# A change to a kernel

A Trainium2 kernel in raw Bass for eight cores. Each change is traced through the code before it is run; then its result is given, and at the end why.

## The inputs

From the reference program:

~~~python
D_MODEL = 1024
BATCH = 8
SEQ = 2048
DEPTH = 1
DEC_BATCH = 128
DEC_SEQ = 8
PAST_LEN = 8192
WINDOW = 128
A_HEADS = 8
A_KV_HEADS = 2
A_HEAD_DIM = 64
A_GROUP = A_HEADS // A_KV_HEADS
B_HEADS = 4
B_KEY_DIM = 128
B_VAL_DIM = 128
CONV_W = 4
DN_CHUNK = 64
CONV_DIM = B_HEADS * (2 * B_KEY_DIM + B_VAL_DIM)
D_FF = 2816
EPS = 1e-6
IN_SIZES = (A_HEADS * A_HEAD_DIM, A_KV_HEADS * A_HEAD_DIM, A_KV_HEADS * A_HEAD_DIM,
            CONV_DIM, B_HEADS * B_VAL_DIM, B_HEADS, B_HEADS, D_MODEL, D_MODEL)
IN_DIM = sum(IN_SIZES)
def setup_inputs(seed: int = 0) -> dict:
    key = jax.random.key(seed)
    ks = iter(jax.random.split(key, 32))
    def nrm(shape, scale=1.0):
        return scale * jax.random.normal(next(ks), shape, jnp.float32)
    def gain(n):
        return 1.0 + 0.02 * nrm((DEPTH, n))
    win_buf = min(WINDOW, PAST_LEN)
    dt = jnp.exp(jax.random.uniform(next(ks), (DEPTH, B_HEADS), jnp.float32, math.log(1e-3), math.log(1e-1)))
    return {
        'x_prompt': nrm((BATCH, SEQ, D_MODEL)),
        'x_sample': nrm((DEC_BATCH, DEC_SEQ, D_MODEL)),
        'cache_swa_k': nrm((DEPTH, DEC_BATCH, win_buf, A_KV_HEADS, A_HEAD_DIM)),
        'cache_swa_v': nrm((DEPTH, DEC_BATCH, win_buf, A_KV_HEADS, A_HEAD_DIM)),
        'state_conv': nrm((DEPTH, DEC_BATCH, CONV_W - 1, CONV_DIM)),
        'state_delta': nrm((DEPTH, DEC_BATCH, B_HEADS, B_KEY_DIM, B_VAL_DIM), 0.1),
        'ffn1_norm_pre': gain(D_MODEL),
        'ffn1_norm_post': gain(D_MODEL),
        'ffn1_w_up': nrm((DEPTH, D_MODEL, 2 * D_FF), D_MODEL ** -0.5),
        'ffn1_w_down': nrm((DEPTH, D_FF, D_MODEL), D_FF ** -0.5),
        'mix_norm_pre': gain(D_MODEL),
        'mix_norm_post': gain(D_MODEL),
        'w_in': nrm((DEPTH, D_MODEL, IN_DIM), D_MODEL ** -0.5),
        'attn_sinks': nrm((DEPTH, A_HEADS)),
        'conv_w': nrm((DEPTH, CONV_W, CONV_DIM), CONV_W ** -0.5),
        'dn_a_log': jnp.log(jax.random.uniform(next(ks), (DEPTH, B_HEADS), jnp.float32, 1.0, 16.0)),
        'dn_dt_bias': jnp.log(jnp.expm1(dt)),
        'dn_out_norm': gain(B_VAL_DIM),
        'w_branch_a': nrm((DEPTH, A_HEADS * A_HEAD_DIM, D_MODEL), (A_HEADS * A_HEAD_DIM) ** -0.5),
        'w_branch_b': nrm((DEPTH, B_HEADS * B_VAL_DIM, D_MODEL), (B_HEADS * B_VAL_DIM) ** -0.5),
        'w_out': nrm((DEPTH, D_MODEL, D_MODEL), D_MODEL ** -0.5),
        'ffn2_norm_pre': gain(D_MODEL),
        'ffn2_norm_post': gain(D_MODEL),
        'ffn2_w_up': nrm((DEPTH, D_MODEL, 2 * D_FF), D_MODEL ** -0.5),
        'ffn2_w_down': nrm((DEPTH, D_FF, D_MODEL), D_FF ** -0.5),
    }
~~~

## The kernel

This version passes the check below. Parts that the changes do not touch are left out, as marked.

~~~python
import numpy as np
import concourse.bass as bass
import concourse.mybir as mybir
from concourse.bass_utils import run_bass_kernel_spmd
F32 = mybir.dt.float32
BF16 = mybir.dt.bfloat16
AF = mybir.ActivationFunctionType
ALU = mybir.AluOpType
AX = mybir.AxisListType
D = 1024
DFF = 2816
NCORE = 8
EPS = 1e-6
NEG = -1e30
CF_NAMES = ['ident', 'ones', 'U_p', 'SL_p', 'U_s', 'SL_s']
CB_NAMES = ['ident', 'ones', 'negid', 'alpha', 'MB_p', 'm_prev', 'm_cur', 'm_prev0', 'm_cur0']
CS_NAMES = ['MB_s', 'BM', 'ms00', 'ms01', 'ms10', 'ms11', 'ms20', 'ms21', 'ms30', 'ms31']
CF = {n: i for i, n in enumerate(CF_NAMES)}
CB = {n: i for i, n in enumerate(CB_NAMES)}
CS = {n: i for i, n in enumerate(CS_NAMES)}
# ... lines 21 to 31 left out
    def by(self, *key):
        assert self.counted.get(key, self.value + self.step) == self.value + self.step, key
        self.value += self.step
        self.counted[key] = self.value
        return self.sem, self.step
    def at(self, *key):
        assert key in self.counted or not self.all_counted, (self.sem.name, key)
        return self.sem, self.counted.get(key, self.step)
# ... lines 40 to 45 left out
    def wait_ge(self, sem, value):
        if self.known.get(sem.name, 0) < value:
            self.known[sem.name] = value
            self.e.wait_ge(sem, value)
# ... lines 50 to 52 left out
        self.at = at
# ... lines 54 to 62 left out
def make_consts():
# ... lines 64 to 73 left out
    cf = np.stack([np.asarray(c[n], np.float32) for n in CF_NAMES], axis=1)
# ... lines 75 to 96 left out
    return [np.ascontiguousarray(a) for a in (cf, cb, cs)]
# ... lines 98 to 105 left out
def bank(k, b, n=512):
# ... lines 107 to 111 left out
def C(k, n):
    return k.cf[:, CF[n], :]
# ... lines 114 to 119 left out
def declare(nc, counted):
    k = Shared()
    k.nc, k.sig = nc, {}
# ... lines 123 to 127 left out
    k.cache_k, k.cache_v = din('cache_k', [16, 128, 128]), din('cache_v', [16, 128, 128])
    k.st_conv, k.st_delta = din('st_conv', [48, 1536]), din('st_delta', [16, 4, 128, 128])
    k.cf_d, k.cb_d = din('cf_in', [128, len(CF_NAMES), 128]), din('cb_in', [128, len(CB_NAMES), 128])
    k.cs_d = din('cs_in', [128, len(CS_NAMES), 128])
# ... lines 132 to 134 left out
    k.w_down = [din('w_down1', [128, 22, D]), din('w_down2', [128, 22, D])]
# ... lines 136 to 140 left out
    k.nk_s, k.nv_s = dout('nk_s', [16, 128, 128]), dout('nv_s', [16, 128, 128])
# ... lines 142 to 150 left out
    k.cf, k.cb = r.put('cf', [len(CF_NAMES), 128], F32), r.put('cb', [len(CB_NAMES), 128], BF16)
# ... lines 152 to 156 left out
    k.wup, k.wdn = r.put('wup', [22, 2, 8, 128], BF16), r.put('wdn', [22, D], BF16)
# ... lines 158 to 191 left out
    k.S, k.tmpS = r.put('S', [4, 128], F32), r.put('tmpS', [4, 128], F32)
# ... lines 193 to 212 left out
    k.nmax, k.rden, k.Obf = r.put('nmax', [8], F32), r.put('rden', [8], F32), r.put('Obf', [512], BF16)
    k.oast = r.put('oast', [2, 4, 128], BF16)
    k.obst = r.put('obst', [2, 4, 128], BF16)
    k.cvout, k.kvout = r.put('cvout', [1536], F32), r.put('kvout', [256], F32)
    last = r.at
    r = Region(nc, sam, W + 135168)
    k.cvd, k.qr, k.rdS = r.put('cvd', [16, 2, 128], BF16), r.put('qr', [4, 128], BF16), r.put('rdS', [512], F32)
    r = Region(nc, last, end)
    k.ck, k.kcT, k.vdup = r.put('ck', [16, 128], BF16), r.put('kcT', [16, 128], BF16), r.put('vdup', [2, 128], BF16)
    r = Region(nc, last, end)
    k.qz = r.put('qz', [16, 128], BF16)
    r = Region(nc, sam, W + 135168)
    k.scraw = r.put('scraw', [1536], F32)
    r = Region(nc, sam, W + 135168)
    k.Sst, k.Ssb = r.put('Sst', [16, 128], F32), r.put('Ssb', [16, 128], BF16)
    r = Region(nc, last, end)
    k.Zk, k.kdm = r.put('Zk', [16 * 136], BF16), r.put('kdm', [16, 128], BF16)
    r = Region(nc, W, pend)
    k.wgate, k.wbr = r.put('wgate', [16, 8, 128], BF16), r.put('wbr', [16, 4, 128], BF16)
    k.wo = r.put('wo', [8, D], BF16)
    r = Region(nc, W + 90112, W + 135168)
    k.hC = [r.put('hC%d' % i, [4, 8, 128], BF16) for i in range(2)]
    k.oaC = [r.put('oaC%d' % i, [4, 4, 128], BF16) for i in range(2)]
    k.obC = [r.put('obC%d' % i, [4, 4, 128], BF16) for i in range(2)]
    r = Region(nc, fence, end)
    k.mT = [r.put('mT%d' % i, [8, 512], BF16) for i in range(2)]
    k.sga = [r.put('sga%d' % i, [512], F32) for i in range(2)]
    k.sgb = [r.put('sgb%d' % i, [512], F32) for i in range(2)]
# ... lines 241 to 247 stand in the diff
        for i in range(2):
            sig('%s%d' % (name, i), 16)
    for j in range(11):
        sig('wup_in%d' % j, 16)
    for j in range(4):
        sig('wdn_in%d' % j, 16)
        sig('wfm_in%d' % j, 16)
        sig('wmrg_in%d' % j, 16)
    for name in (
            'small_exp', 'sq', 'root', 'sg', 'ssq2', 'pe_free', 'stc', 'silu', 'l2ln', 'rn', 'soft_a', 'd2s', 'eg', 'kdsc', 'nt',
            'pt', 'xs', 'sbf', 'osq', 'oln', 'orn', 'p_exp', 'ptA', 'oa', 'kct', 'sgate',
            'negA', 'sinks', 'recip', 'hb', 'hT', 'actT', 'r_sum', 'post', 'soft_v', 'spec', 'sct', 'conv_s', 'conv', 'kqv', 'nn',
            'qkd', 'kdec', 'pw', 'yw', 'vnew', 'tmps', 's_new', 'oz', 'nmax', 'ptD', 'rden', 'onorm', 'oaS', 'mm', 'state',
            'zero', 'x_add', 'hist_in', 'hist_out', 'sqb', 'ug', 'd2b', 'd2i', 'y0', 'qd', 'kde', 'sqq', 'ob', 'kz', 'vz', 'qz',
            'cvz', 'ssb', 'zk', 'kdm', 'mT',
            'tr', 'g_mm', 'u_mm', 'out_mm', 'dense', 'sct_tr', 'l2_mm', 'dec_mm', 'gq', 'dn_tr', 'lvl_mm', 'scan_mm', 'att_mm',
            'gate_mm'):
        sig(name)
    return k
def weave(*lists):
    out = [((i + 0.5) / len(x), n, v) for n, x in enumerate(lists) for i, v in enumerate(x)]
    return [v for _, _, v in sorted(out, key=lambda y: y[:2])]
def next_tiles(groups, gi, i):
    if gi + 1 >= len(groups):
        return []
    n, m = len(groups[gi]), len(groups[gi + 1])
    base = sum(len(g) for g in groups[:gi + 1])
    return [base + j for j in range(m) if j * n // m == i]
def first(groups, gi):
    return sum(len(g) for g in groups[:gi])
def proj_units(gi):
# ... lines 279 to 284 left out
    for i, t in enumerate(MIX_GROUPS[gi]):
# ... lines 286 to 291 left out
def mixer_plan():
    plan = proj_units(0)
    plan.insert(6, ('mtr',))
    sample = ['dec', 'ck', 'kkt', 'a0', 'ntr', 'b0', 'l1', 'c0', 'l2', 'a1', 'l3', 'b1', 'l4', 'c1', 'l5', 'l6', 'yl', 'ss0', 'ss1', 'ss2',
# ... lines 296 to 298 left out
    for gi in range(2, 5):
# ... lines 300 to 325 left out
    gi = 0 if d == 0 else 1 + (d - 1) // 4
# ... lines 327 to 336 left out
def pe_norm_transposes(q, k, w, places):
    S = k.sig
    for j, n in enumerate(places):
        q.wait_ge(*S['hb'].at(w, n))
        if j == 0 and n > 0:
            q.wait_ge(*S['hT'].at(w, n - 1))
        if j >= 2:
            q.wait_ge(*S['hT'].at(w, places[j - 2]))
        pe_transpose(q, k, w, n, j % 2, k.hb[:, n % 2, :])
def up_order(w, gi):
    return (list(range(16, 22)) + list(range(16))) if w == 2 and gi == 0 else list(range(22))
def pe_ffn(q, k, w):
    e, S = q.e, k.sig
    for gi, tiles in enumerate(FFN_GROUPS):
# ... lines 351 to 353 left out
        for i, j in enumerate(up_order(w, gi)):
# ... lines 355 to 367 left out
            x.then_inc(*S['g_mm'].by(w, gi, i))
# ... lines 369 to 375 left out
        for i in range(nt):
# ... lines 377 to 382 left out
            for hh in range(2):
                for j in range(22):
                    if gi == 0 and i == 0 and hh == 0 and j in (0, 6, 12, 17):
                        q.wait_ge(*S['wdn_in%d' % (0, 6, 12, 17).index(j)].at(w))
                    x = e.matmul(bank(k, b + hh), lhsT=k.actT[:, j, i * 128:(i + 1) * 128], rhs=k.wdn[:, j, hh * 512:(hh + 1) * 512],
                                 start=(j == 0), stop=(j == 21))
                x.then_inc(*S['out_mm'].by(w, n, hh))
            pe_norm_transposes(q, k, w, next_tiles(FFN_GROUPS, gi, i))
# ... lines 391 to 397 left out
    S = k.sig
# ... lines 399 to 404 left out
    e, S = q.e, k.sig
    kind, gi, u = p[0], p[1], p[-1]
# ... lines 407 to 413 left out
        e.matmul(bank(k, b, T), lhsT=Cb(k, 'ones'), rhs=k.sqb[:, 0:T], start=True, stop=True).then_inc(*S['dense'].by(u))
# ... lines 415 to 440 left out
def pe_attention(q, k, d, step):
    e, S = q.e, k.sig
    gi, i, sl = where(d)
    g = int(step[1]) if step != 'od' else 0
    rows = slice(g * 64, (g + 1) * 64)
    if step[0] == 'a':
# ... lines 447 to 475 left out
        else:
            q.wait_ge(*S['qz'].at())
            q.wait_ge(*S['cs_in'].at())
# ... lines 479 to 528 left out
def pe_cache_keys(q, k):
    e, S = q.e, k.sig
    q.wait_ge(*S['ck_in'].at())
    for half in range(2):
        for b8 in range(8):
            x = e.transpose(out=bank16(k, 2 + half)[:, hcol(b8)], in_=k.ck[:, half * 8 + b8, :], identity=Cb(k, 'ident'))
        x.then_inc(*S['att_mm'].by('kc', half))
def pe_prep(q, k, d, step):
    e, S = q.e, k.sig
    gi, i, sl = where(d)
    sfx = '_s' if d == 0 else '_p'
    if step == 'dec':
# ... lines 541 to 546 left out
        if d == 0:
            q.wait_ge(*S['cs_in'].at())
        e.matmul(bank(k, 4), lhsT=C(k, 'SL' + sfx), rhs=flat(k.Ug[:, :, :]), start=True, stop=False)
        mb = Cs(k, 'MB_s') if d == 0 else Cb(k, 'MB_p')
        e.matmul(bank(k, 4), lhsT=Cb(k, 'ident'), rhs=heads(mb), start=False, stop=True).then_inc(*S['dec_mm'].by('e', d))
        e.matmul(bank(k, 5), lhsT=C(k, 'ones'), rhs=flat(k.Ug[:, :, :]), start=True, stop=True).then_inc(*S['dec_mm'].by('g', d))
        e.matmul(bank(k, 6, 4), lhsT=C(k, 'SL' + sfx), rhs=k.gcol[sl][:, i, :], start=True, stop=True).then_inc(*S['dec_mm'].by('k', d))
# ... lines 554 to 595 left out
    e, S = q.e, k.sig
# ... lines 597 to 605 left out
    e, S = q.e, k.sig
    gi, i, sl = where(d)
# ... lines 608 to 641 left out
    e, S = q.e, k.sig
    q.wait_ge(*S['oz'].at(d))
    q.wait_ge(*S['sqq'].at(d))
    e.matmul(bank(k, 7), lhsT=Cb(k, 'ones'), rhs=flat(k.osq[:, :, :]), start=True, stop=False)
    e.matmul(bank(k, 7), lhsT=Cb(k, 'alpha'), rhs=flat(k.sqq[:, :, :]), start=False, stop=True).then_inc(*S['scan_mm'].by('n', d))
def pe_scan_sample(q, k, h):
    e, S = q.e, k.sig
# ... lines 649 to 653 left out
    q.wait_ge(*S['ssb'].at(h))
    q.wait_ge(*S['zk'].at(h))
    e.matmul(k.ps[:, 7, hcol(h)], lhsT=k.KQV[0][:, 0, h, 2, :], rhs=Cb(k, 'negid'), start=True, stop=False)
    for b in range(16):
        x = e.matmul(k.ps[:, 7, hcol(h)], lhsT=zk(k, b), rhs=k.Ssb[:, b, :], start=False, stop=(b == 15))
    x.then_inc(*S['scan_mm'].by('x', 0, h))
    q.wait_ge(*S['xs'].at(0, h))
    e.matmul(k.ps[:, 6, hcol(h)], lhsT=k.WT[:, h, :], rhs=k.Xs[:, h, :], start=True, stop=True).then_inc(*S['scan_mm'].by('v', 0, h))
    q.wait_ge(*S['qd'].at(0))
    for b in range(16):
        cols = slice(8 * b, 8 * b + 8)
        e.matmul(k.ps[:, 7, h * 128 + 8 * b:h * 128 + 8 * b + 8], lhsT=k.Ssb[:, b, :], rhs=k.qd[0][:, h, cols],
                 start=(b == 0), stop=False)
    q.wait_ge(*S['vnew'].at(0, h))
    x = e.matmul(k.ps[:, 7, hcol(h)], lhsT=k.vnew[:, h, :], rhs=k.QKd[0][:, h, :], start=False, stop=True)
    x.then_inc(*S['scan_mm'].by('o', 0, h))
    q.wait_ge(*S['kdm'].at(h))
    if h > 0:
        q.wait_ge(*S['state'].at(h - 1))
    for b in range(16):
        x = e.matmul(k.ps[:, 2 + b // 4, hcol(b % 4)], lhsT=k.kdm[:, b, :], rhs=k.vnew[:, h, :], start=True, stop=True)
    x.then_inc(*S['scan_mm'].by('k', 0, h))
def zk(k, b):
    return k.Zk[:, b * 128:(b + 1) * 128]
UNIT = {}
for _p in PLAN:
    if _p[0] in ('pk', 'pq', 'tm', 'conv', 'pz', 'l2', 'spec'):
        UNIT[_p[:-1]] = _p[-1]
# ... lines 682 to 687 stand in the diff
            ch = half * 6 + c6
            x = q.e.transpose(out=k.ps[:, 2 + half, c6 * 48:(c6 + 1) * 48], in_=k.scraw[0:48, hcol(ch)],
                              identity=C(k, 'ident')[0:48, 0:48])
        x.then_inc(*S['sct_tr'].by(half))
    for p in PLAN:
        if p[0] == 'mtr':
            q.wait_ge(*S['post'].at(0, 16))
            pe_mixer_transpose(q, k, 16, 6)
        elif p[0] == 'D':
            step, d = p[1], p[2]
            if step == 'ck':
                q.wait_ge(*S['sct'].at(1))
                pe_cache_keys(q, k)
            elif step in PREP:
                if d == 0 and step == 'dec':
                    q.wait_ge(*S['hT'].at('m', 16))
                pe_prep(q, k, d, step)
            elif step in ATT:
                if d == 0 and step == 'a0':
                    q.wait_ge(*S['kct'].at(1))
                pe_attention(q, k, d, step)
            elif step[:2] == 'ss':
                pe_scan_sample(q, k, int(step[2]))
            elif d == 0:
                if step == 'sn':
                    pe_scan_norm(q, k, 0)
            else:
                pe_scan(q, k, d, step)
        elif p[0] not in ('silu', 'soft'):
            pe_project(q, k, p)
def pe_merge(q, k):
    e, S = q.e, k.sig
    q.wait_ge(*S['oln'].at(16))
    hu = 0
    for gi, tiles in enumerate(MIX_GROUPS):
        nt, sl = len(tiles), gi % 2
        T = nt * 128
        q.wait_ge(*S['hC_in%d' % sl].at(gi))
        for c8 in range(8):
            if gi == 0:
                q.wait_ge(*S['wmrg_in%d' % (c8 // 2)].at(1))
            for half in range(2):
                b = (hu % 3) * 2
                if hu >= 3:
                    q.wait_ge(*S['mm'].at(hu - 3))
                for c in range(8):
                    x = e.matmul(bank(k, b, T), lhsT=k.wgate[:, 2 * c8 + half, c, :], rhs=k.hC[sl][:, 0:nt, c, :],
                                 start=(c == 0), stop=(c == 7))
                x.then_inc(*S['gate_mm'].by('g', hu))
                if c8 == 0:
                    q.wait_ge(*S['oC_in%d' % sl].at(gi, 1))
                src = k.oaC[sl] if half == 0 else k.obC[sl]
                for c in range(4):
                    x = e.matmul(bank(k, b + 1, T), lhsT=k.wbr[:, 2 * c8 + half, c, :], rhs=src[:, 0:nt, c, :],
                                 start=(c == 0), stop=(c == 3))
                x.then_inc(*S['gate_mm'].by('b', hu))
# ... lines 744 to 753 stand in the diff
    q.wait_ge(*S['wo_in'].at())
    q.wait_ge(*S['mT'].at(gi, 7))
    if gi < 4 or i < 2:
        if n > 0:
            q.wait_ge(*S['post'].at(1, n - 1) if gi < 4 or i == 0 else S['mm'].at(79))
    else:
        q.wait_ge(*S['post'].at(1, n - 2))
    for hh in range(2):
        for c in range(8):
            x = e.matmul(bank(k, b + hh), lhsT=k.mT[gi % 2][:, c, i * 128:(i + 1) * 128], rhs=k.wo[:, c, hh * 512:(hh + 1) * 512],
                         start=(c == 0), stop=(c == 7))
        x.then_inc(*S['out_mm'].by(1, n, hh))
def pe_program(e, k):
    q = Engine(e)
    S = k.sig
    q.wait_ge(*S['cb_in'].at())
    q.wait_ge(*S['const_in'].at('last'))
    pe_norm_transposes(q, k, 0, [0, 1, 2, 3])
    pe_ffn(q, k, 0)
    pe_mixer(q, k)
    pe_merge(q, k)
    pe_ffn(q, k, 2)
def act_norm(q, k, w, n):
    e, S = q.e, k.sig
    s = n % 2
    q.wait_ge(*S['Xn_in%d' % s].at(w, n))
    q.wait_ge(*S['sq'].so_far())
    e.activation(out=k.sqj[:, :], in_=k.Xn[:, s, :], func=AF.Square, accum_out=k.ssq[:, s:s + 1]).then_inc(*S['sq'].by(w, n))
    q.wait_ge(*S['sq'].at(w, n))
    if n >= 2:
        q.wait_ge(*S['hb'].at(w, n - 2))
    e.activation(out=k.rstd[:, s:s + 1], in_=k.ssq[:, s:s + 1], func=AF.Sqrt, bias=EPS, scale=1.0 / D).then_inc(*S['root'].by(w, n))
def act_mixer_norm(q, k, n):
    e, S = q.e, k.sig
# ... lines 788 to 796 left out
    e, S = q.e, k.sig
# ... lines 798 to 805 left out
def act_ffn(q, k, w):
    e, S = q.e, k.sig
    for gi, tiles in enumerate(FFN_GROUPS):
        n0, nt = first(FFN_GROUPS, gi), len(tiles)
        T = nt * 128
        for i in range(22):
            q.wait_ge(*S['g_mm'].at(w, gi, i))
# ... lines 813 to 819 left out
        for i in range(nt):
            for m in next_tiles(FFN_GROUPS, gi, i):
                act_norm(q, k, w, m)
# ... lines 823 to 826 left out
    e, S = q.e, k.sig
    kind, gi, u = p[0], p[1], p[-1]
# ... lines 829 to 877 left out
    e, S = q.e, k.sig
# ... lines 879 to 897 left out
    e, S = q.e, k.sig
# ... lines 899 to 908 left out
def act_step(q, k, step, d):
    e, S = q.e, k.sig
    gi, i, sl = where(d)
# ... lines 912 to 967 left out
        q.wait_ge(*S['att_mm'].at('o', d))
        if d >= 2:
            q.wait_ge(*S['oa_out%d' % p].at(d - 2))
        e.copy(out=k.oast[:, p, :, :], in_=bank16(k, 2)[:, 0:512].rearrange("p (c n) -> p c n", n=128)).then_inc(*S['oa'].by(d))
    elif step == 'ck':
        for half in range(2):
            q.wait_ge(*S['att_mm'].at('kc', half))
            e.copy(out=k.kcT[:, half * 8:(half + 1) * 8, :],
                   in_=bank16(k, 2 + half).rearrange("p (b n) -> p b n", n=128)).then_inc(*S['kct'].by(half))
    elif step[:2] == 'ss':
        h = int(step[2])
        q.wait_ge(*S['scan_mm'].at('x', 0, h))
        e.copy(out=k.Xs[:, h, :], in_=k.ps[:, 7, hcol(h)]).then_inc(*S['xs'].by(0, h))
def act_merge(q, k):
    e, S = q.e, k.sig
    hu = 0
    for gi, tiles in enumerate(MIX_GROUPS):
        T = len(tiles) * 128
        for c8 in range(8):
            x = c8 % 2
            if c8 >= 2:
                q.wait_ge(*S['mT'].at(gi, c8 - 2))
            elif gi > 0:
                q.wait_ge(*S['mT'].at(gi - 1, 6 + c8))
            for half in range(2):
                q.wait_ge(*S['gate_mm'].at('g', hu))
                dst = k.sga[x] if half == 0 else k.sgb[x]
                e.activation(out=dst[:, 0:T], in_=bank(k, (hu % 3) * 2, T), func=AF.Sigmoid).then_inc(*S['sgate'].by(hu))
# ... lines 996 to 1008 stand in the diff
    q.wait_ge(*S['const_in'].at('last'))
    e.activation(out=k.negA[:, :], in_=k.smallp[:, 0:4], func=AF.Exp).then_inc(*S['small_exp'].by())
    for n in range(4):
        act_norm(q, k, 0, n)
    act_ffn(q, k, 0)
    for p in PLAN:
        if p[0] == 'mtr':
            act_mixer_norm(q, k, 16)
        elif p[0] == 'D':
            if p[1] == 'dec' and p[2] == 0:
                q.wait_ge(*S['zero'].at())
            act_step(q, k, p[1], p[2])
        elif p[0] == 'silu':
            act_silu(q, k, p[1], p[2])
        elif p[0] == 'soft':
            act_soft(q, k, p[1])
        else:
            act_project(q, k, p)
    act_merge(q, k)
    act_ffn(q, k, 2)
def dve_hb(q, k, w, n):
    e, S = q.e, k.sig
    s = n % 2
    q.wait_ge(*S['root'].at(w, n))
    e.reciprocal(out=k.rstd[:, s:s + 1], in_=k.rstd[:, s:s + 1]).then_inc(*S['recip'].by(w, n))
    q.wait_ge(*S['recip'].at(w, n))
    if n >= 2:
        q.wait_ge(*S['tr'].at(w, n - 2))
    e.tensor_scalar(out=k.hb[:, s, :], in0=k.Xn[:, s, :], scalar1=k.rstd[:, s:s + 1], scalar2=None,
                    op0=ALU.mult).then_inc(*S['hb'].by(w, n))
def dve_evict(q, k, w, n, place, bankno):
    e, S = q.e, k.sig
    q.wait_ge(*S['tr'].at(w, n))
    e.tensor_tensor(out=k.hT[:, :, place * 128:(place + 1) * 128], in0=bank16(k, bankno).rearrange("p (c n) -> p c n", n=128),
                    in1=bc(k.gpreT[:, w, :].unsqueeze(2), [128, 8, 128]), op=ALU.mult).then_inc(*S['hT'].by(w, n))
def dve_mixer_hb(q, k, n):
    e, S = q.e, k.sig
# ... lines 1046 to 1053 left out
    e, S = q.e, k.sig
# ... lines 1055 to 1060 left out
def dve_post(q, k, ph, n, b):
    e, S = q.e, k.sig
    q.wait_ge(*S['ssq2'].at(ph, n, 1))
    q.wait_ge(*S['post'].so_far())
    e.tensor_tensor(out=k.r1[:, :], in0=k.ss2[:, 0:1], in1=k.ss2[:, 1:2], op=ALU.add).then_inc(*S['r_sum'].by(ph, n))
    q.wait_ge(*S['root'].at('p', ph, n))
    e.reciprocal(out=k.r1[:, :], in_=k.r1[:, :]).then_inc(*S['recip'].by('p', ph, n))
    q.wait_ge(*S['recip'].at('p', ph, n))
    q.wait_ge(*S['gpost_in'].at(ph))
    if n > 0:
        q.wait_ge(*S['x_add'].at(ph, n - 1))
    for hh in range(2):
        x = e.scalar_tensor_tensor(out=k.tmp[:, hh * 512:(hh + 1) * 512], in0=bank(k, b + hh), scalar=k.r1[:, 0:1],
                                   in1=k.gpost[:, hh * 512:(hh + 1) * 512], op0=ALU.mult, op1=ALU.mult)
    x.then_inc(*S['post'].by(ph, n))
def dve_ffn(q, k, w):
    e, S = q.e, k.sig
    for gi, tiles in enumerate(FFN_GROUPS):
        n0, nt = first(FFN_GROUPS, gi), len(tiles)
        T = nt * 128
        for i, j in enumerate(up_order(w, gi)):
# ... lines 1082 to 1089 left out
        for i in range(nt):
# ... lines 1091 to 1093 left out
            for m in new[:2]:
                dve_hb(q, k, w, m)
            if w == 0 and i >= 1:
                dve_mixer_hb(q, k, n - 1)
            dve_post(q, k, w, n, 6 if i % 2 == 0 else 4)
            for x, m in enumerate(new):
                dve_evict(q, k, w, m, m - m0, x % 2)
                if x + 2 < len(new):
                    dve_hb(q, k, w, new[x + 2])
# ... lines 1103 to 1105 left out
CONV_NO = {c: i for i, c in enumerate(CONV_ORDER)}
def dve_conv(q, k, p):
    e, S = q.e, k.sig
    gi, ch, u = p[1], p[2], p[3]
# ... lines 1110 to 1129 left out
    e, S = q.e, k.sig
# ... lines 1131 to 1156 left out
def dve_spec(q, k, p):
    e, S = q.e, k.sig
    gi, i, m, u = p[1:]
    q.wait_ge(*S['dense'].at(u))
    if gi > 0:
        q.wait_ge(*S['small_out'].at('sample'))
# ... lines 1163 to 1168 left out
    e, S = q.e, k.sig
# ... lines 1170 to 1175 left out
def dve_step(q, k, step, d):
    e, S = q.e, k.sig
    gi, i, sl = where(d)
# ... lines 1179 to 1240 left out
    elif step[0] == 'c' and step != 'ck':
# ... lines 1242 to 1255 left out
    e, S = q.e, k.sig
# ... lines 1257 to 1263 left out
            q.wait_ge(*S['att_mm'].at('o', d - 1))
        e.tensor_tensor(out=k.Obf[:, g * 256:(g + 1) * 256].rearrange("p (c n) -> p c n", n=64), in0=O[:, :, 0:64],
                        in1=bc(k.rden[:, g * 4:(g + 1) * 4].unsqueeze(2), [128, 4, 64]), op=ALU.mult).then_inc(*S['onorm'].by(d, g))
        return
    if g == 1:
        q.wait_ge(*S['oaS'].at(0))
    e.reciprocal(out=k.rdS[:, :], in_=bank(k, 2)).then_inc(*S['rden'].by(d, g))
    q.wait_ge(*S['rden'].at(d, g))
    for c in range(4):
        h = g * 4 + c
        rows = slice((h % 2) * 64, (h % 2) * 64 + 64)
        x = e.tensor_tensor(out=k.oast[rows, 0, h // 2, :].rearrange("p (b t) -> p b t", t=8),
                            in0=k.ps[rows, 3, :].rearrange("p (b x t) -> p b x t", x=4, t=8)[:, :, c, :],
                            in1=k.rdS[rows, :].rearrange("p (b x t) -> p b x t", x=4, t=8)[:, :, c, :], op=ALU.mult)
    x.then_inc(*S['oaS'].by(g))
def dve_merge(q, k):
    e, S = q.e, k.sig
    hu = 0
    for gi, tiles in enumerate(MIX_GROUPS):
        T = len(tiles) * 128
        for c8 in range(8):
            x = c8 % 2
            for half in range(2):
                q.wait_ge(*S['gate_mm'].at('b', hu))
                q.wait_ge(*S['sgate'].at(hu))
                dst = k.sga[x] if half == 0 else k.sgb[x]
                e.tensor_tensor(out=dst[:, 0:T], in0=bank(k, (hu % 3) * 2 + 1, T), in1=dst[:, 0:T],
                                op=ALU.mult).then_inc(*S['mm'].by(hu))
# ... lines 1292 to 1306 stand in the diff
    q.wait_ge(*S['const_in'].at('last'))
    e.tensor_copy(out=k.shl[:, 0, :], in_=k.smallp[:, 8:16])
    e.tensor_copy(out=k.sks[:, 0, :], in_=k.smallp[:, 20:22]).then_inc(*S['sinks'].by('high'))
    q.wait_ge(*S['sinks'].at('high'))
    e.tensor_tensor(out=k.shl[:, 1, :], in0=k.smallp[:, 8:16], in1=k.shl[:, 0, :], op=ALU.subtract)
    e.tensor_tensor(out=k.sks[:, 1, :], in0=k.smallp[:, 20:22], in1=k.sks[:, 0, :], op=ALU.subtract).then_inc(*S['sinks'].by())
    q.wait_ge(*S['small_exp'].at())
    e.tensor_scalar(out=k.negA[:, :], in0=k.negA[:, :], scalar1=-1.0, scalar2=None, op0=ALU.mult).then_inc(*S['negA'].by())
    new = [0, 1, 2, 3]
    for m in new[:2]:
        dve_hb(q, k, 0, m)
    for m in new:
        dve_evict(q, k, 0, m, m, m % 2)
        if m + 2 < 4:
            dve_hb(q, k, 0, m + 2)
    dve_ffn(q, k, 0)
    for half in range(2):
        q.wait_ge(*S['sct_tr'].at(half))
        e.tensor_copy(out=k.scT[:, half * 6:(half + 1) * 6, :],
                      in_=k.ps[:, 2 + half, 0:288].rearrange("p (c n) -> p c n", n=48)).then_inc(*S['sct'].by(half))
    for p in PLAN:
        if p[0] == 'mtr':
            dve_mixer_hb(q, k, 16)
            dve_mixer_evict(q, k, 16, 6)
        elif p[0] == 'D':
            if p[1] == 'dec' and p[2] == 0:
                q.wait_ge(*S['zero'].at())
            dve_step(q, k, p[1], p[2])
        elif p[0] == 'conv':
            dve_conv(q, k, p)
        elif p[0] == 'soft':
            dve_soft(q, k, p[1])
        elif p[0] == 'l2':
            gi, h = p[1], p[2]
            nt = len(MIX_GROUPS[gi])
            q.wait_ge(*S['rn'].at(gi, h))
            if gi >= 2:
                q.wait_ge(*S['kde'].at(last_of(gi - 2)))
            e.tensor_tensor(out=k.KQV[gi % 2][:, 0:nt, h, 0, :], in0=k.acc[:, h, 0:nt * 128].rearrange("p (t n) -> p t n", n=128),
                            in1=k.rn[:, 0:nt * 128].rearrange("p (t n) -> p t n", n=128), op=ALU.mult).then_inc(*S['kqv'].by(gi, h))
        elif p[0] == 'spec':
            dve_spec(q, k, p)
    dve_merge(q, k)
    dve_ffn(q, k, 2)
def pool_add(q, k, ph, n):
    e, S = q.e, k.sig
    s = n % 2
    q.wait_ge(*S['Xr_in%d' % s].at(ph, n))
    q.wait_ge(*S['post'].at(ph, n))
    e.tensor_tensor(out=k.Xr[:, s, :], in0=k.Xr[:, s, :], in1=k.tmp[:, :], op=ALU.add).then_inc(*S['x_add'].by(ph, n))
# ... lines 1357 to 1365 stand in the diff
        q.wait_ge(*S['u_mm'].at(0, 4, (b1 * 2048 + 4095) // 4096 - 1))
        e.dma_start(out=k.wfm[:, b0:b1, :, :].rearrange("p b c n -> p b (c n)"), in_=k.w_fm[:, b0:b1, :]).then_inc(*S['wfm_in%d' % i].by())
    q.wait_ge(*S['u_mm'].at(0, 4, 11))
    e.dma_start(out=k.wtm[:, :, :], in_=k.w_tm[:, :, :]).then_inc(*S['wtm_in'].by())
def load_merge(q, k):
    e, S = q.e, k.sig
    q.wait_ge(*S['dense'].at(NDENSE - 1))
    q.wait_ge(*S['kqv'].at(4, 3))
    q.wait_ge(*S['conv'].at(4, 11))
    q.wait_ge(*S['silu'].at(4, 'z', 3))
    q.wait_ge(*S['spec'].at(NDENSE - 1))
    q.wait_ge(*S['hist_out'].so_far())
    for i in range(4):
        b = slice(4 * i, 4 * i + 4)
        e.dma_start(out=k.wgate[:, b, :, :].rearrange("p b c n -> p b (c n)"), in_=k.w_gate[:, b, :]).then_inc(*S['wmrg_in%d' % i].by(0))
        e.dma_start(out=k.wbr[:, b, :, :].rearrange("p b c n -> p b (c n)"), in_=k.w_br[:, b, :]).then_inc(*S['wmrg_in%d' % i].by(1))
    e.dma_start(out=k.wo[:, :, :], in_=k.w_o[:, :, :]).then_inc(*S['wo_in'].by())
def pool_mixer_start(q, k):
    e, S = q.e, k.sig
    q.wait_ge(*S['out_mm'].at(0, 16, 1))
    e.dma_start(out=k.cs[:, :, :], in_=k.cs_d[:, :, :]).then_inc(*S['cs_in'].by())
    for s in range(2):
        e.memset(k.Vb[s][:, :, :, 64:65], 1.0)
    e.memset(k.Vb[1][:, 0, :, 0:64], 0.0)
    e.memset(k.kT[1][:, 0:128], 0.0)
    e.memset(k.hist[:, :, :], 0.0).then_inc(*S['zero'].by('W'))
def pool_mixer_rest(q, k):
    e, S = q.e, k.sig
# ... lines 1394 to 1399 left out
    e.dma_start(out=k.ck[:, :, :], in_=k.cache_k.rearrange("b s d -> s b d")).then_inc(*S['ck_in'].by())
    q.wait_ge(*S['sct_tr'].at(1))
    for g in range(2):
        for x in range(2):
            e.dma_start(out=k.cvd[:, :, g, x * 64:(x + 1) * 64], in_=k.cache_v[:, :, g * 64:(g + 1) * 64].rearrange("b s d -> s b d")
                        ).then_inc(*S['cv_in'].by(2 * g + x))
def pool_project(q, k, p):
    e, S = q.e, k.sig
    kind, gi = p[0], p[1]
# ... lines 1409 to 1434 left out
def pool_step(q, k, step, d):
    e, S = q.e, k.sig
    gi, i, sl = where(d)
# ... lines 1438 to 1487 left out
    elif step == 'ck':
# ... lines 1489 to 1491 left out
def pool_sample_attention(q, k):
    e, S = q.e, k.sig
# ... lines 1494 to 1501 left out
    e.memset(k.kcT[:, :, 0:1], 0.0)
    e.memset(k.qz[:, :, :], 0.0).then_inc(*S['cvz'].by('qz'))
    q.wait_ge(*S['cvz'].at('qz'))
    qz = k.qz[:, :, :].rearrange("p (q b) n -> p q b n", b=4)
    for b in range(4):
        for c in range(4):
            x = e.tensor_copy(out=qz[:, :, b, 32 * b + 8 * c:32 * b + 8 * c + 8], in_=qs[:, c, :, b, :])
    x.then_inc(*S['qz'].by())
    q.wait_ge(*S['cv_in'].at(3))
    e.memset(k.cvd[0:1, :, :, :], 0.0).then_inc(*S['cvz'].by())
def pool_sample_scan(q, k, h):
    e, S = q.e, k.sig
    if h == 0:
        q.wait_ge(*S['oaS'].at(1))
        e.memset(k.Zk[:, :], 0.0).then_inc(*S['cvz'].by('zk'))
        q.wait_ge(*S['cvz'].at('zk'))
        q.wait_ge(*S['kdec'].at(0))
    else:
        q.wait_ge(*S['scan_mm'].at('k', 0, h - 1))
        q.wait_ge(*S['zk'].so_far())
    q.wait_ge(*S['state_in'].at(h))
    e.tensor_copy(out=k.Ssb[:, :, :], in_=k.Sst[:, :, :]).then_inc(*S['ssb'].by(h))
    e.tensor_copy(out=k.Zk[:, :].rearrange("p (b n) -> p b n", n=136)[:, :, 0:8],
                  in_=k.kde[0][:, h, :].rearrange("p (b t) -> p b t", t=8)).then_inc(*S['zk'].by(h))
    e.tensor_tensor(out=k.kdm[:, :, :], in0=bc(k.kdec[0][:, h, :].unsqueeze(1), [128, 16, 128]),
                    in1=bc(Cs(k, 'BM')[:, 0:16].unsqueeze(2), [128, 16, 128]), op=ALU.mult).then_inc(*S['kdm'].by(h))
def pool_merge(q, k):
# ... lines 1529 to 1534 stand in the diff
        T = len(tiles) * 128
        for c8 in range(8):
            hu = (gi * 8 + c8) * 2
            q.wait_ge(*S['mm'].at(hu + 1))
            e.tensor_tensor(out=k.mT[gi % 2][:, c8, 0:T], in0=k.sga[c8 % 2][:, 0:T], in1=k.sgb[c8 % 2][:, 0:T],
# ... lines 1540 to 1567 stand in the diff
            if p[1] == 'dec' and p[2] == 14:
                load_merge(q, k)
            if p[1] == 'dec' and p[2] == 0:
                pool_mixer_rest(q, k)
            pool_step(q, k, p[1], p[2])
        elif p[0] in ('conv', 'l2'):
            pool_project(q, k, p)
    pool_merge(q, k)
    for n in range(17):
        pool_add(q, k, 2, n)
def sp_load(q, k, ph, n):
    e, S = q.e, k.sig
    s = n % 2
    if n >= 2:
        q.wait_ge(*S['x_out%d' % s].at(ph, n - 2))
        if ph == 0:
            q.wait_ge(*S['hb'].at('m', n - 2))
    elif ph == 1:
        pass
    elif ph == 2:
        q.wait_ge(*S['x_out%d' % s].at(1, 16 - s))
    t = MIX_SEQ[n] if ph == 1 else FFN_SEQ[n]
    if ph == 0:
        src = k.x_s if t == 16 else k.x_p[t * 128:(t + 1) * 128, :]
    else:
        src = k.x1_d[t] if ph == 1 else k.x2_d[t]
    e.dma_start(out=k.Xr[:, s, :], in_=src).then_inc(*S['Xr_in%d' % s].by(ph, n))
def sp_store(q, k, ph, n):
    e, S = q.e, k.sig
# ... lines 1597 to 1601 left out
    else:
        dst = k.x1_d[t] if ph == 0 else k.x2_d[t]
    e.dma_start(out=dst, in_=k.Xr[:, s, :]).then_inc(*S['x_out%d' % s].by(ph, n))
    if ph == 0:
        q.wait_ge(*S['hT'].at('m', n))
        e.dma_start(out=k.h1_d[t], in_=k.hTm[:, s, :]).then_inc(*S['h1_out%d' % s].by(n))
def sp_norm_load(q, k, w, n):
    e, S = q.e, k.sig
    t = FFN_SEQ[n]
    if n >= 2:
        q.wait_ge(*S['hb'].at(w, n - 2))
    if w == 0:
        src = k.x_s if t == 16 else k.x_p[t * 128:(t + 1) * 128, :]
    else:
        m = MIX_SEQ.index(t)
        q.wait_ge(*S['x_out%d' % (m % 2)].at(1, m))
        src = k.x2_d[t]
    e.dma_start(out=k.Xn[:, n % 2, :], in_=src).then_inc(*S['Xn_in%d' % (n % 2)].by(w, n))
def sp_ffn(q, k, w):
    slots = [(gi, i) for gi, tiles in enumerate(FFN_GROUPS) for i in range(len(tiles))]
    for m in next_tiles(FFN_GROUPS, 0, 0):
        sp_norm_load(q, k, w, m)
    for n, (gi, i) in enumerate(slots):
        sp_load(q, k, w, n)
        for m in next_tiles(FFN_GROUPS, gi, i)[2:]:
            sp_norm_load(q, k, w, m)
        if n + 1 < len(slots):
            for m in next_tiles(FFN_GROUPS, *slots[n + 1])[:2]:
# ... lines 1630 to 1637 stand in the diff
    if gi == 0:
        q.wait_ge(*S['u_mm'].at(0, 4, 21))
    else:
        q.wait_ge(*S['dense'].at(max(u for p, u in UNIT.items() if p[1] == gi - 1)))
    for t in tiles:
        n = FFN_SEQ.index(t)
        q.wait_ge(*S['h1_out%d' % (n % 2)].at(n))
    e.dma_start(out=k.hB[:, 0:len(tiles), :, :].rearrange("p t c n -> p t (c n)"),
                in_=k.h1_d[tiles[0]:tiles[0] + len(tiles)].rearrange("t p x -> p t x")).then_inc(*S['hB_in'].by(gi))
def sp_specials(q, k, gi, i):
    e, S = q.e, k.sig
    out = S['small_out']
    q.wait_ge(*S['spec'].at(UNIT[('spec', gi, i, 3)]))
    if gi == 0:
        for b in range(16):
            e.dma_start(out=k.nk_s[b, 120:128, :], in_=k.kvout[8 * b:8 * b + 8, 0:128]).then_inc(*out.by('nk', b))
            e.dma_start(out=k.nv_s[b, 120:128, :], in_=k.kvout[8 * b:8 * b + 8, 128:256]).then_inc(*out.by('nv', b))
            e.dma_start(out=k.ncv_s[b, :, :], in_=k.cvout[8 * b + 5:8 * b + 8, :]).then_inc(*out.by(*(('ncv', b) if b < 15 else ('sample',))))
    else:
        e.dma_start(out=k.nk_p[:, :], in_=k.kvout[:, 0:128]).then_inc(*out.by('nkp'))
        e.dma_start(out=k.nv_p[:, :], in_=k.kvout[:, 128:256]).then_inc(*out.by('nvp'))
        e.dma_start(out=k.ncv_p[:, :], in_=k.cvout[125:128, :]).then_inc(*out.by('prompt'))
def sp_mixer(q, k):
    e, S = q.e, k.sig
    q.wait_ge(*S['out_mm'].at(0, 16, 1))
    e.dma_start(out=k.scraw[0:48, :], in_=k.st_conv[:, :]).then_inc(*S['scraw_in'].by())
    sp_group_load(q, k, 0)
    sp_store(q, k, 0, 16)
    sp_group_load(q, k, 1)
    for p in PLAN:
# ... lines 1668 to 1671 left out
        elif p[0] == 'D' and p[1] in ('ss0', 'ss1', 'ss2', 'ss3'):
# ... lines 1673 to 1675 left out
            else:
                q.wait_ge(*S['state_out'].at(h - 1))
            e.dma_start(out=k.Sst[:, :, :], in_=k.st_delta[:, h].rearrange("b d e -> d b e")).then_inc(*S['state_in'].by(h))
            q.wait_ge(*S['state'].at(h))
            e.dma_start(out=k.nd_s[:, h].rearrange("b d e -> d b e"), in_=k.Sst[:, :, :]).then_inc(*S['state_out'].by(h))
# ... lines 1681 to 1688 left out
    e.dma_start(out=k.nd_p.rearrange("h d e -> d h e"), in_=k.S[:, :, :]).then_inc(*S['nd_out'].by())
def sp_merge_load(q, k, gi):
    e, S = q.e, k.sig
    tiles, sl = MIX_GROUPS[gi], gi % 2
    ts = slice(tiles[0], tiles[0] + len(tiles))
    if gi >= 2:
        q.wait_ge(*S['gate_mm'].at('b', 16 * (gi - 1) - 1))
    e.dma_start(out=k.hC[sl][:, 0:len(tiles), :, :].rearrange("p t c n -> p t (c n)"),
                in_=k.h1_d[ts].rearrange("t p x -> p t x")).then_inc(*S['hC_in%d' % sl].by(gi))
    e.dma_start(out=k.oaC[sl][:, 0:len(tiles), :, :].rearrange("p t c n -> p t (c n)"),
                in_=k.oa_d[ts].rearrange("t p x -> p t x")).then_inc(*S['oC_in%d' % sl].by(gi, 0))
    e.dma_start(out=k.obC[sl][:, 0:len(tiles), :, :].rearrange("p t c n -> p t (c n)"),
                in_=k.ob_d[ts].rearrange("t p x -> p t x")).then_inc(*S['oC_in%d' % sl].by(gi, 1))
def sp_gpost(q, k, ph):
    q.e.dma_start(out=k.gpost[:, :], in_=k.gpost_d[:, ph, :]).then_inc(*k.sig['gpost_in'].by(ph))
def sp_merge(q, k):
    S = k.sig
    q.wait_ge(*S['oln'].at(16))
    q.wait_ge(*S['oz'].at(16))
    q.wait_ge(*S['sqq'].at(16))
    for s in range(2):
        q.wait_ge(*S['oa_out%d' % s].at(16 - s))
        q.wait_ge(*S['ob_out%d' % s].at(16 - s))
    sp_merge_load(q, k, 0)
    sp_merge_load(q, k, 1)
    q.wait_ge(*S['nd_out'].at())
    sp_gpost(q, k, 1)
    for gi in range(1, 6):
        for i in range(len(MIX_GROUPS[gi - 1])):
            n = first(MIX_GROUPS, gi - 1) + i
# ... lines 1719 to 1749 stand in the diff
    sp_ffn(q, k, 2)
    for s in range(2):
        q.wait_ge(*S['x_out%d' % s].at(2, 16 - s))
    q.wait_ge(*S['nd_out'].at())
    q.wait_ge(*S['small_out'].at('prompt'))
    q.wait_ge(*S['state_out'].at(3))
def build(counted):
    nc = bass.Bass("TRN2", target_bir_lowering=False)
    k = declare(nc, counted)
    with nc.Block() as block:
        @block.tensor
        def _(e):
            pe_program(e, k)
        @block.scalar
        def _(e):
            act_program(e, k)
        @block.vector
        def _(e):
            dve_program(e, k)
        @block.gpsimd
        def _(e):
            pool_program(e, k)
        @block.sync
        def _(e):
            sp_program(e, k)
    return nc
def build_nc():
    counted = {}
    build(counted)
    return build(counted)
def prep_inputs(inp):
# ... lines 1781 to 1810 left out
    shared = {
        'cf_in': carr, 'cb_in': cbarr, 'cs_in': csarr, 'gpost': gpost, 'gpreT': gpreT, 'smallp': smallp, 'convw': convw,
# ... lines 1813 to 1817 left out
    for c in range(NCORE):
# ... lines 1819 to 1821 left out
        m['cache_k'] = f(np.asarray(inp['cache_swa_k'])[0, 16 * c:16 * c + 16].reshape(16, 128, 128))
        m['cache_v'] = f(np.asarray(inp['cache_swa_v'])[0, 16 * c:16 * c + 16].reshape(16, 128, 128))
# ... lines 1824 to 1828 left out
def kernel(**inputs):
# ... lines 1830 to 1842 left out
    nk_s = g('nk_s').reshape(1, 128, 128, 2, 64)
    nv_s = g('nv_s').reshape(1, 128, 128, 2, 64)
    ncv_s = g('ncv_s').reshape(1, 128, 3, 1536)
    nd_s = g('nd_s').reshape(1, 128, 4, 128, 128)
    return (y_p, y_s, nk_p, nv_p, ncv_p, nd_p, nk_s, nv_s, ncv_s, nd_s)
~~~

## The check

Each version is built for the chip and then run in the instruction-level simulator with its race detector on. The run must end, and the outputs must be finite and agree with the reference within bounds. A version can fail by a data race, a semaphore race, a deadlock, NaN or inf, wrong values, a read of memory that it has not written, or a refusal by the build. The simulator fills memory that was never written with NaN and refuses most reads of bytes that still belong to an earlier tile.

## Change 1, to the kernel above

~~~diff
--- before.py
+++ after.py
@@ -241,7 +241,7 @@
     k.ps = nc.alloc_psum_tensor("ps", [128, 8, 512], F32)
     def sig(name, step=1):
         k.sig[name] = Signal(nc, name, counted, step)
-    for name in ('const_in', 'cb_in', 'gpost_in', 'scraw_in', 'cs_in', 'ck_in', 'cv_in', 'state_in', 'state_out', 'nd_out',
+    for name in ('const_in', 'cf_in', 'cb_in', 'gpost_in', 'scraw_in', 'cs_in', 'ck_in', 'cv_in', 'state_in', 'state_out', 'nd_out',
                  'small_out', 'hB_in', 'wo_in', 'wtm_in'):
         sig(name, 16)
     for name in ('Xn_in', 'Xr_in', 'x_out', 'h1_out', 'oa_out', 'ob_out', 'hC_in', 'oC_in'):
@@ -682,6 +682,7 @@
 def pe_mixer(q, k):
     S = k.sig
     q.wait_ge(*S['scraw_in'].at())
+    q.wait_ge(*S['cf_in'].at())
     q.wait_ge(*S['hT'].at('m', 15))
     for half in range(2):
         for c6 in range(6):
@@ -744,10 +745,12 @@
                 hu += 1
             if gi > 0 and c8 % 2 == 1 and c8 // 2 < len(MIX_GROUPS[gi - 1]):
                 pe_output(q, k, gi - 1, c8 // 2, 6)
-    for i in range(4):
+    q.wait_ge(*S['mm'].at(77))
+    pe_norm_transposes(q, k, 2, [0, 1])
+    pe_output(q, k, 4, 0, 6)
+    pe_norm_transposes(q, k, 2, [2, 3])
+    for i in range(1, 4):
         pe_output(q, k, 4, i, 6 if i % 2 == 0 else 4)
-        if i % 2 == 1:
-            pe_norm_transposes(q, k, 2, [i - 1, i])
 def pe_output(q, k, gi, i, b):
     e, S = q.e, k.sig
     n = first(MIX_GROUPS, gi) + i
@@ -996,13 +999,12 @@
                 hu += 1
             if gi > 0 and c8 % 2 == 1 and c8 // 2 < len(MIX_GROUPS[gi - 1]):
                 act_post(q, k, 1, first(MIX_GROUPS, gi - 1) + c8 // 2, 6)
-    act_norm(q, k, 2, 0)
-    act_norm(q, k, 2, 1)
+            if gi == 4 and c8 in (4, 6):
+                act_norm(q, k, 2, c8 // 2 - 2)
+    act_norm(q, k, 2, 2)
+    act_norm(q, k, 2, 3)
     for i in range(4):
         act_post(q, k, 1, first(MIX_GROUPS, 4) + i, 6 if i % 2 == 0 else 4)
-        if i % 2 == 1 and i == 1:
-            act_norm(q, k, 2, 2)
-            act_norm(q, k, 2, 3)
 def act_program(e, k):
     q = Engine(e)
     S = k.sig
@@ -1292,15 +1294,16 @@
                 hu += 1
             if gi > 0 and c8 % 2 == 1 and c8 // 2 < len(MIX_GROUPS[gi - 1]):
                 dve_post(q, k, 1, first(MIX_GROUPS, gi - 1) + c8 // 2, 6)
-    dve_hb(q, k, 2, 0)
-    dve_hb(q, k, 2, 1)
-    for i in range(4):
+            if gi == 4 and c8 in (5, 7):
+                dve_hb(q, k, 2, (c8 - 5) // 2)
+    for m in range(2):
+        dve_evict(q, k, 2, m, m, m)
+        dve_hb(q, k, 2, m + 2)
+    dve_post(q, k, 1, 13, 6)
+    for m in range(2, 4):
+        dve_evict(q, k, 2, m, m, m % 2)
+    for i in range(1, 4):
         dve_post(q, k, 1, first(MIX_GROUPS, 4) + i, 6 if i % 2 == 0 else 4)
-        if i % 2 == 1:
-            for m in (i - 1, i):
-                dve_evict(q, k, 2, m, m, m % 2)
-                if m + 2 < 4:
-                    dve_hb(q, k, 2, m + 2)
 def dve_program(e, k):
     q = Engine(e)
     S = k.sig
@@ -1357,9 +1360,9 @@
 def load_up(q, k, w, pair):
     q.e.dma_start(out=k.wup[:, 2 * pair:2 * pair + 2, :, :, :].rearrange("p j g c n -> p j (g c n)"),
                   in_=k.w_up[w // 2][:, 2 * pair:2 * pair + 2, :]).then_inc(*k.sig['wup_in%d' % pair].by(w))
-def load_down(q, k, w):
-    for i, (j0, j1) in enumerate([(0, 6), (6, 12), (12, 17), (17, 22)]):
-        q.e.dma_start(out=k.wdn[:, j0:j1, :], in_=k.w_down[w // 2][:, j0:j1, :]).then_inc(*k.sig['wdn_in%d' % i].by(w))
+def load_down(q, k, w, part):
+    j0, j1 = ((0, 6), (6, 12), (12, 17), (17, 22))[part]
+    q.e.dma_start(out=k.wdn[:, j0:j1, :], in_=k.w_down[w // 2][:, j0:j1, :]).then_inc(*k.sig['wdn_in%d' % part].by(w))
 def load_projections(q, k):
     e, S = q.e, k.sig
     for i, (b0, b1) in enumerate([(0, 5), (5, 9), (9, 17), (17, 21)]):
@@ -1529,6 +1532,8 @@
     e, S = q.e, k.sig
     q.wait_ge(*S['oln'].at(16))
     q.wait_ge(*S['oz'].at(16))
+    q.wait_ge(*S['oC_in0'].at(0, 1))
+    q.wait_ge(*S['oC_in1'].at(1, 1))
     for pair in range(8, 11):
         load_up(q, k, 2, pair)
     for gi, tiles in enumerate(MIX_GROUPS):
@@ -1540,28 +1545,40 @@
                             op=ALU.add).then_inc(*S['mT'].by(gi, c8))
             if gi == 4 and c8 % 2 == 1:
                 load_up(q, k, 2, c8 // 2)
+            if gi == 4 and c8 == 4:
+                load_up(q, k, 2, 4)
             if gi > 0 and c8 % 2 == 1 and c8 // 2 < len(MIX_GROUPS[gi - 1]):
                 pool_add(q, k, 1, first(MIX_GROUPS, gi - 1) + c8 // 2)
-    load_up(q, k, 2, 4)
+    pool_add(q, k, 1, 13)
     load_up(q, k, 2, 5)
-    load_down(q, k, 2)
-    for n in range(13, 16):
-        pool_add(q, k, 1, n)
+    pool_add(q, k, 1, 14)
+    load_down(q, k, 2, 0)
+    pool_add(q, k, 1, 15)
     q.wait_ge(*S['out_mm'].at(1, 16, 1))
     load_up(q, k, 2, 6)
+    pool_add(q, k, 1, 16)
     load_up(q, k, 2, 7)
-    pool_add(q, k, 1, 16)
+    for part in range(1, 4):
+        load_down(q, k, 2, part)
 def pool_program(e, k):
     q = Engine(e)
     S = k.sig
     e.dma_start(out=k.cb[:, :, :], in_=k.cb_d[:, :, :]).then_inc(*S['cb_in'].by())
-    for pair in range(11):
+    for n in range(2):
+        q.wait_ge(*S['Xn_in%d' % n].at(0, n))
+    load_up(q, k, 0, 0)
+    load_up(q, k, 0, 1)
+    for n in range(2, 4):
+        q.wait_ge(*S['Xn_in%d' % (n % 2)].at(0, n))
+    for pair in range(2, 11):
         load_up(q, k, 0, pair)
-    load_down(q, k, 0)
+    for part in range(4):
+        load_down(q, k, 0, part)
     for n in range(17):
         if n == 13:
             load_projections(q, k)
         pool_add(q, k, 0, n)
+    q.wait_ge(*S['cf_in'].at())
     pool_mixer_start(q, k)
     for p in PLAN:
         if p[0] == 'D':
@@ -1630,8 +1647,14 @@
                 sp_norm_load(q, k, w, m)
         if n > 0:
             sp_store(q, k, w, n - 1)
+        if w == 0 and n == 6:
+            sp_caches(q, k)
     if w == 2:
         sp_store(q, k, w, 16)
+def sp_caches(q, k):
+    e, S = q.e, k.sig
+    e.dma_start(out=k.nk_s[:, 0:120, :], in_=k.cache_k[:, 8:128, :]).then_inc(*S['small_out'].by('ck'))
+    e.dma_start(out=k.nv_s[:, 0:120, :], in_=k.cache_v[:, 8:128, :]).then_inc(*S['small_out'].by('cv'))
 def sp_group_load(q, k, gi):
     e, S = q.e, k.sig
     tiles = MIX_GROUPS[gi]
@@ -1719,31 +1742,30 @@
             sp_load(q, k, 1, n)
             if n > 0:
                 sp_store(q, k, 1, n - 1)
+            if gi == 4 and i == 0:
+                sp_norm_load(q, k, 2, 0)
+                sp_norm_load(q, k, 2, 1)
             if gi == 5 and i == 0:
                 sp_norm_load(q, k, 2, 2)
                 sp_norm_load(q, k, 2, 3)
         if gi + 1 <= 4:
             sp_merge_load(q, k, gi + 1)
-        if gi == 4:
-            for n in range(2):
-                sp_norm_load(q, k, 2, n)
     sp_store(q, k, 1, 16)
     q.wait_ge(*S['post'].at(1, 16))
     sp_gpost(q, k, 2)
 def sp_program(e, k):
     q = Engine(e)
     S = k.sig
-    e.dma_start(out=k.cf[:, :, :], in_=k.cf_d[:, :, :]).then_inc(*S['const_in'].by('cf'))
+    sp_norm_load(q, k, 0, 0)
+    sp_norm_load(q, k, 0, 1)
     e.dma_start(out=k.gpreT[:, :, :], in_=k.gpreT_d[:, :, :]).then_inc(*S['const_in'].by('gpreT'))
     e.dma_start(out=k.smallp[:, :], in_=k.smallp_d[:, :]).then_inc(*S['const_in'].by('smallp'))
     e.dma_start(out=k.convw[:, :, :], in_=k.convw_d[:, :, :]).then_inc(*S['const_in'].by('last'))
-    sp_norm_load(q, k, 0, 0)
-    sp_norm_load(q, k, 0, 1)
-    sp_gpost(q, k, 0)
     sp_norm_load(q, k, 0, 2)
     sp_norm_load(q, k, 0, 3)
-    e.dma_start(out=k.nk_s[:, 0:120, :], in_=k.cache_k[:, 8:128, :]).then_inc(*S['small_out'].by('ck'))
-    e.dma_start(out=k.nv_s[:, 0:120, :], in_=k.cache_v[:, 8:128, :]).then_inc(*S['small_out'].by('cv'))
+    e.dma_start(out=k.cf[:, :, :], in_=k.cf_d[:, :, :]).then_inc(*S['cf_in'].by())
+    q.wait_ge(*S['g_mm'].at(0, 0, 4))
+    sp_gpost(q, k, 0)
     sp_ffn(q, k, 0)
     sp_mixer(q, k)
     sp_merge(q, k)
~~~

### Trace

1. Hunks in diff order.
- declare: new `cf_in`, step 16.
- pe_mixer: waits `cf_in`.
- pe_merge tail: `mm.at(77)`, transposes [0, 1] into banks 0 and 1, `pe_output(4, 0, 6)`, transposes [2, 3], then outputs 1 to 3.
- act_merge: norms 0 and 1 move into group 4 at c8 = 4 and 6; norms 2 and 3 precede the last posts.
- dve_merge: `dve_hb` 0 and 1 at c8 = 5 and 7; evicts 0 to 3 surround post 13.
- load_down takes a part.
- pool_merge: waits on `oC_in0`, `oC_in1`; `wup` pair 4 earlier; `wdn` parts and adds interleaved.
- pool_program: weight loads gated by `Xn_in`; `cf_in` wait.
- sp_ffn, sp_caches: cache copies at n = 6.
- sp_merge: Xn loads 0 and 1 at gi = 4, i = 0.
- sp_program: `cf` later on its own semaphore; gpost after `g_mm.at(0, 0, 4)`.

2. `cf_in` and `const_in`. `const_in` now has three increments (gpreT, smallp, last), so `at('last')` is 48 rather than 64, a full count. Who reads `cf`? PE waits before its `C(k, 'ident')` transposes in pe_mixer, and Pool waits before pool_mixer_start. DVE waits `sct_tr`, signalled by PE after its `cf_in` wait, before its PLAN loop. Direct ACT reads of `cf` are not printed. The printed readers are closed by `q.wait_ge(*S['cf_in'].at())`.

3. Can the start deadlock? SP issues Xn 0 and 1, the constants, then Xn 2 and 3 (waiting `hb(0, 0)` and `hb(0, 1)`). Those need ACT and DVE with `const_in`, already issued. DVE's hb 2 waits `tr(0, 0)`, and PE needs `cb_in`, which Pool issues first. Pool holds pairs 2 to 10 until Xn 2 and 3 land; nothing there needs pairs 2 to 10. SP then waits `g_mm.at(0, 0, 4)`, which needs `wup` pairs 0 to 2 and hT 0 to 3, all obtainable without gpost. dve_post waits `gpost_in` later. No cycle.

4. Cache copies. `small_out` increments 'ck' and 'cv' still precede every sp_specials increment in SP order, so counted values are unchanged. Their DRAM rows 0 to 119 do not meet rows 120 to 127. Closed by the slice `k.nk_s[:, 0:120, :]`.

5. Weight loads over merge buffers. `wup` pairs are 8192 bytes. `wgate` is 32768 bytes (pairs 0 to 3), `wbr` 16384 (pairs 4 and 5), `wo` 16384 (pairs 6 and 7). Is pair 4 after c8 = 4 too early? It covers `wbr` entries 0 to 7, used at c8 = 0 to 3. Pool has waited `mm(73)` and DVE waited `gate_mm` 'b' 73, so those matmuls are finished. Pair 5 comes after the loop, covering entries 8 to 15, after `mm(79)`. Pairs 6 and 7 follow `out_mm.at(1, 16, 1)`. Part 0 of `wdn` is bytes 0 to 12287 of the hC0/hC1 area, read last by gate matmuls that `mm(79)` covers. Sound.

6. `oC_in0.at(0, 1)` is 32 and `oC_in1.at(1, 1)` is 32. The next increment of `oC_in0` (group 2) follows `gate_mm` 'b' 15, and PE waited 32 before that, so only the first two increments can meet the wait. SP issues both loads without needing pool_merge. No hang.

7. Xn in the tail. SP's load of Xn 2 and 3 sits at gi = 5, i = 0, after the store of n = 12, and waits `hb(2, 0)`, `hb(2, 1)`. DVE gives hb 1 after c8 = 7 and post 12. ACT's norms 2 and 3 then precede act_post 13. DVE evicts 0, hb 2, evicts 1, hb 3, then post 13; `root(2, 3)` needs only `hb(2, 1)` and Xn 3. PE's transposes [0, 1] precede output 13, so `tr` comes in time. No cycle here.

8. The PE tail's banks. Group 4 is hu 64 to 79, with `b = (hu % 3) * 2`:
- hu 77: 77 % 3 = 2, banks 4 and 5.
- hu 78: 78 % 3 = 0, banks 0 and 1.
- hu 79: 79 % 3 = 1, banks 2 and 3.

The new transposes take `j % 2`, so n = 0 writes bank 0 and n = 1 writes bank 1; dve_evict reads `bank16(k, m)` with m = 0, 1, which agrees. Bank 0 last held the gate product of hu 78, read by ACT: `e.activation(out=dst[:, 0:T], in_=bank(k, (hu % 3) * 2, T), func=AF.Sigmoid)` giving `sgate(78)`. Bank 1 held the branch product of hu 78, read by DVE before `mm(78)`. The new wait is `mm.at(77)`, which frees banks 4 and 5. Does anything else before the transpose imply the hu 78 reads?

9. PE's route after `gate_mm` 'b' 78: hu 79 waits `mm(76)`; then c8 = 7 is odd, so `pe_output(q, k, 3, 3, 6)` with n = 12 waits `mT(3, 7)` and `post(1, 11)`. DVE makes post 11 after c8 = 5, i.e. after `mm(75)`. Next come `mm(77)` and `hb(2, 0)`. DVE issues hb 0 at c8 = 5, also before hu 76. None of these is after `sgate(78)`.

10. For bank 1, j = 1 waits `hb(2, 1)`. DVE issues it at c8 = 7, whose `recip` and `root` waits sit after the hu 79 multiply in DVE order; the hb instruction waits on its own semaphores, and the strict FIFO of VectorE puts the hu 78 read before it. Bank 1 is covered by that. Bank 0 has no such cover: j = 0 waits only `hb.at(2, 0)`, and `if j == 0 and n > 0` is false for n = 0.

11. Is the overlap reachable? ACT reaches sigmoid 78 only after act_norm(2, 1) at c8 = 6 and the wait `mT(4, 5)`, with the gate product possibly waiting in bank 0. PE meanwhile has only `mm(77)` to clear. A transpose into bank 0 can then run beside, or before, the sigmoid read. The Trainium skill's PSUM page states that TensorE writing and ScalarE reading one bank and quadrant at once is a collision that the hardware does not arbitrate. pe_transpose's body is left out; the visible callers do its waiting, and no printed line supplies the order.

12. The removed order: previously the transposes came after `pe_output(4, 1, 4)`, which waits `mm.at(79)`, covering `sgate(78)`. Now that wait follows the transposes. Output 13's `mT(4, 7)` also comes after transposes [0, 1]. Transposes [2, 3] are behind it and behind `hT(2, 1)`, so they are safe.

13. Weighing. Startup, weight reloads and semaphore counts close. The one open place is the transpose of n = 0 into PSUM bank 0 against ACT's sigmoid of hu 78, where `mm.at(77)` is one half-unit short. Wrong sigmoid input could follow, but the unordered access would be met first by the race detector. The forecast is a data race in PSUM.

Verdict before the run: it fails with a data race (chance of passing: 6 in 100).

### Result

The version failed with a data race.

~~~text
PsumBankConflict: PSUM bank conflict (core 0): PE WRITE(ps) and the earlier Activation READ(ps) both use PSUM bank 0, partitions 0-31, and nothing orders them: the earlier instruction is Activation instruction #1111 and engine PE is only synchronized with Activation instructions through #1108.
Prior Instruction I-14946 : ACT Activation out=[dt.float32@sga1_172_set:[[512, 128], [1, 512]]] in=[dt.float32@ps_set:[[4096, 128], [1, 512]], 0, 1, 0] func=ActivationFunctionType.Sigmoid  update:S[sgate]++1
Current Instruction I-9559 :  PE Matmult out=[dt.bfloat16@ps_set:[[8192, 128], [1, 128]]] in=[dt.bfloat16@cb_44_set:[[1152, 128], [1, 128]], dt.bfloat16@hb_54_set:[[2048, 128], [1, 128]]] start_tensor_calc=True stop_tensor_calc=True is_transpose=True tile_size=(128, 128) tile_position=(0, 0) 
~~~

## Trying a fix

Steps 8 to 11 found this: Activation #1111, the `sga1` sigmoid, is hu 78; PE's transpose is n = 0 in bank 0, synchronized only through #1108. `mm.at(78)` supplies the order. Likely also needed: `post(1, 16)` before `pe_ffn(q, k, 2)`, since `hT(2, 3)` now precedes posts 14 to 16.

~~~diff
--- before.py
+++ after.py
@@ -746,5 +746,5 @@
             if gi > 0 and c8 % 2 == 1 and c8 // 2 < len(MIX_GROUPS[gi - 1]):
                 pe_output(q, k, gi - 1, c8 // 2, 6)
-    q.wait_ge(*S['mm'].at(77))
+    q.wait_ge(*S['mm'].at(78))
     pe_norm_transposes(q, k, 2, [0, 1])
     pe_output(q, k, 4, 0, 6)
@@ -776,4 +776,5 @@
     pe_mixer(q, k)
     pe_merge(q, k)
+    q.wait_ge(*S['post'].at(1, 16))
     pe_ffn(q, k, 2)
 def act_norm(q, k, w, n):
~~~

DVE waits `sgate(78)` before `mm(78)`, so both reads of banks 0 and 1 precede the transposes. Neither operation needs those transposes. Post 16 needs only outputs already issued, so the second wait closes no cycle and keeps the feed-forward matmuls off banks 4 to 7. No count changes. What remains is a fault in left-out lines, such as memory shared by `hT`, now written earlier; that risk is modest. Chance of passing: 86 in 100.

The patched version passed the check.

The run confirms `mm.at(78)` as a cure; the patched version was not run on a chip. No message asked for the `post(1, 16)` wait, a guess at left-out lines of `pe_ffn`: it holds all of PE's `pe_ffn` behind post 16, which the reported conflict does not need. The forecast's "Post 16 needs only outputs already issued" is false: `dve_post` also waits `root`, `gpost_in` and `x_add(1, 15)`.

## Why change 1 failed

The deciding rule, from the Trainium skill's PSUM page, is that two engines on one bank and quadrant must be ordered; the chip raises `PSUM_COLLISION`, and colliding reads mostly get wrong data. A chip would be harmed whenever the two overlap, and also when the transpose lands first and the sigmoid reads its data; how often was not measured. Before the change, `mm.at(79)` in `pe_output(q, k, 4, 1, 4)` stood ahead of the transposes.

The trace in hindsight. The forecast was right, and by the true cause. The deciding steps 8 to 12 hold, step 12 naming the lost protection.

Step 11 rested on the left-out body of pe_transpose; the message settles that it adds no order there. Step 2 left unseen ACT reads of `cf` open, and step 3 rested partly on the left-out body of pe_ffn; the patched version keeps both arrangements and passed the check.

The trace did not ask what `hT(2, 3)` had implied about posts 14 to 16 before the evictions moved. Whether left-out waits in pe_ffn already cover those banks cannot be read from the printed lines, and the one run does not show whether the `post(1, 16)` wait is needed. It stands after the transposes, so it cannot order them after `sgate(78)`; only `mm.at(78)` does.

To carry over. When work is moved earlier on PE into a PSUM bank from a rotating set, compute which half-unit last used that bank and check that the wait covers every other engine's last access to it: here ScalarE's read of bank 0 and VectorE's read of bank 1.
